# A change to a kernel

A Trainium2 kernel in raw Bass. Each change is traced through the code before it is run; then its result is given, and at the end why.

## The inputs

From the reference program:

~~~python
D_MODEL = 1024
BATCH = 1
SEQ = 512
DEPTH = 2
CTX_LEN = 256
GRID_W = 64
HEAD_DIM = 64
N_HEADS_A = 8
N_KV_A = 2
N_HEADS_B = 8
N_KV_B = 2
WINDOW = 128
BLOCK = 128
D_FF = -(-8 * D_MODEL // (3 * 256)) * 256
ROPE_THETA = 10000.0
NORM_EPS = 1e-6
NEG_INF = -1e30
Q_A = N_HEADS_A * HEAD_DIM
KV_A = N_KV_A * HEAD_DIM
Q_B = N_HEADS_B * HEAD_DIM
KV_B = N_KV_B * HEAD_DIM
IN_SIZES = (Q_A, KV_A, KV_A, Q_B, KV_B, KV_B, D_MODEL, D_MODEL)
IN_COLS = Q_A + 2 * KV_A + Q_B + 2 * KV_B + 2 * D_MODEL
ROPE_BASE = 10000.0
RW_HEADS = 4
RW_HEAD_DIM = 64
RW_DIM = RW_HEADS * RW_HEAD_DIM
RW_DECAY_RANK = 32
RW_A_RANK = 32
RW_V_RANK = 32
RW_GATE_RANK = 64
RW_GN_EPS = 64e-5
RW_IN = 3 * RW_DIM + RW_DECAY_RANK + RW_A_RANK + RW_GATE_RANK
RET_HEADS = 4
RET_HEAD_DIM = 64
RET_DIM = RET_HEADS * RET_HEAD_DIM
RET_CHUNK = 128
RET_IN = 4 * RET_DIM
MLA_HEADS = 8
MLA_NOPE = 64
MLA_ROPE = 32
MLA_V = 64
MLA_Q_RANK = 384
MLA_KV_RANK = 256
MLA_DIM = MLA_HEADS * MLA_V
ATTN_BLOCK = 128
def setup_inputs(seed=0):
    out = dict(first_inputs(seed))
    for name, value in second_inputs(seed + 1).items():
        if name != "x":
            out[name + "_2"] = value
    return out
def setup_inputs(seed=0):
    import zlib
    import numpy as np
    out = dict(_drawn_inputs(seed))
    spreads = {}
    factors = {'b_ada': 2.802,
     'norm1_g': 8.0,
     'norm2_g': 4.044,
     'q_norm_g': 8.0,
     'k_norm_g': 8.0,
     'sink_a': 8.0,
     'rw_w2_2': 3.706,
     'rw_a0_2': 3.879,
     'rw_k_k_2': 3.875,
     'rw_gn_w_2': 2.873,
     'rw_gn_b_2': 8.0,
     'rw_v0_2': 200.0,
     'mla_q_norm_2': 7.486,
     'mla_kv_norm_2': 4.463,
     'rw_v1_2': 8.0,
     'rw_v2_2': 8.0}
    for name, (base, spread) in spreads.items():
        noise = np.random.default_rng([zlib.crc32(name.encode()), seed]).standard_normal(out[name].shape)
        drawn = base * np.exp(spread * noise) if base else spread * noise
        out[name] = jnp.asarray(drawn.astype(out[name].dtype))
    for name, factor in factors.items():
        out[name] = (out[name] * factor).astype(out[name].dtype)
    return out
~~~

## The kernel

This version passes the check below. Parts that the changes do not touch are left out, as marked.

~~~python
from contextlib import ExitStack
import numpy as np
import concourse.bass as bass
from concourse import mybir
F32 = mybir.dt.float32
F32R = mybir.dt.float32r
I32 = mybir.dt.int32
ALU = mybir.AluOpType
ACT = mybir.ActivationFunctionType
AX_X = mybir.AxisListType.X
P = 128
D = 1024
KD = D // P
S = 512
C = 256
T = S + C
DEPTH = 2
HD = 64
# ... lines 19 to 23 left out
EPS = 1e-6
NEG = -1e30
BANK = 512
UNIT = 1024
RING = 4
SPLIT = 2
Z_KA, Z_VA, Z_KB, Z_VB, Z_QA, Z_QB, Z_GA, Z_GB = 0, 1, 2, 3, 4, 8, 12, 20
# ... lines 31 to 53 left out
    at = 0
# ... lines 55 to 86 left out
        for part in range(2):
# ... lines 88 to 126 left out
    before = i[:, None] < i[None, :]
# ... lines 128 to 137 left out
    before, after = np.where(i[None, :] >= i[:, None], 0.0, NEG), np.where(i[None, :] <= i[:, None], 0.0, NEG)
# ... lines 139 to 169 left out
    at, where, rows = 0, {}, []
# ... lines 171 to 175 left out
class Count:
    def __init__(self, sem):
        self.sem, self.base = sem, 0
    def at(self, n):
        return self.base + n
class Chain:
    def __init__(self, sem):
        self.sem, self.base, self.step, self.loop = sem, 0, 0, None
    def link(self, engine, ins):
        self.step += 1
        ins.then_inc(self.sem, 1)
        value = self.base + self.step
        engine.wait_ge(self.sem, value if self.loop is None else self.loop + value)
    def enter(self, i, per):
        self.base, self.step = self.base + self.step, 0
        self.loop, self.per = i * per, per
    def leave(self, times):
        assert self.step == self.per, (self.step, self.per)
        self.base, self.step, self.loop = self.base + times * self.per, 0, None
class Gemm:
    def __init__(self, tiles, body, units, parts, segs):
        self.tiles, self.body, self.units, self.parts, self.segs = tiles, body, units, parts, segs
        self.turns = (tiles - 2) // body if (tiles - 2) // body >= 2 else 0
def for_tiles(engine, g, emit, chain=None, links=0):
# ... lines 200 to 209 left out
def build(nc, dram, where, where1, where2, n_units):
    with ExitStack() as ctx:
        def count(name):
            return Count(ctx.enter_context(nc.semaphore(name)))
# ... lines 214 to 216 left out
        def at(name, shape, offset=None, dt=F32):
            if offset is None:
                offset = place["end"]
                place["end"] += -(-4 * int(np.prod(shape[1:])) // 32) * 32
            return nc.alloc_sbuf_tensor_at(name, shape, dt, offset=offset, align_bytes=32), offset
        ring, _ = at("ring", [P, RING, UNIT])
        xL, _ = at("xL", [P, KD, S])
        xC, _ = at("xC", [P, KD, C])
        hL, h_at = at("hL", [P, KD, S])
        hC, _ = at("hC", [P, KD, C])
        low, _ = at("low", [P, KD * T], h_at, F32R)
        high, high_at = at("high", [P, KD * T], None, F32R)
        arena, arena_at = at("arena", [P, Z_TILES * T])
        arena_r, _ = at("arena_r", [P, Z_TILES * T], arena_at, F32R)
        small, _ = at("small", [P, sum(n for _, n in where.values())])
        const, _ = at("const", [P, sum(n for _, n in where1.values())])
        mod, _ = at("mod", [P, 48, 2])
        gain, _ = at("gain", [P, 2, KD, 2])
        csil, _ = at("csil", [P, KD, 2])
        cond, _ = at("cond", [P, KD, 4], None, F32R)
        eps, _ = at("eps", [P, 2])
        stat, _ = at("stat", [P, 32])
        neg_sink, _ = at("neg_sink", [P, 8])
        decay_end, _ = at("decay_end", [P, 2, S // CHUNK])
        tmp, _ = at("tmp", [P, 2, T])
        work, work_at = at("work", [P, 2, T])
        rstd, _ = at("rstd", [P, 2, T])
        vtok, _ = at("vtok", [P, T // P, 2 * P])
        w_high, _ = at("w_high", [P, SPLIT, UNIT], work_at, F32R)
# ... lines 246 to 248 left out
        ada_high, _ = at("ada_high", [P, ADA_SPLIT, UNIT], h_at, F32R)
        ada_low, _ = at("ada_low", [P, ADA_SPLIT, UNIT], high_at, F32R)
        inverses, _ = at("inverses", [P, 4, 2, 4, CHUNK], high_at)
        related, _ = at("related", [P, 4, 4, CHUNK], high_at + 8192)
        end_mix, _ = at("end_mix", [P, 4, 4, 2, CHUNK], high_at + 12288)
        states, _ = at("states", [P, S // CHUNK, 2, CHUNK], high_at + 20480)
        early, _ = at("early", [P, 4, 4, CHUNK], h_at)
        reads, _ = at("reads", [P, 4, 4, CHUNK], h_at + 4096)
        start_mix, _ = at("start_mix", [P, 4, 4, 2, CHUNK], h_at + 8192)
        ps = ctx.enter_context(nc.psum_tensor("ps", [P, 8 * BANK], F32))
# ... lines 259 to 269 left out
        values_in = count("values_in")
        left_v = count("left_psum_v")
        left_s = count("left_psum_s")
        act_ready = count("act_ready")
        vec_ready = count("vec_ready")
        pe_ready = count("pe_ready")
        pe_second = count("pe_second")
        pool_ready = count("pool_ready")
        act_second = count("act_second")
        chain_v, chain_s, chain_g = chain("chain_v"), chain("chain_s"), chain("chain_g")
# ... lines 280 to 282 left out
        def col(name, n=0, w=1):
            at, _ = where[name]
            return small[:, at + n:at + n + w]
        def con(name):
            at, n = where1[name]
            return const[:, at:at + n]
        def bank(n, w=BANK):
            return ps[:, n * BANK:n * BANK + w]
        stream = {"used": 0, "sent": 0, "split": 0}
        def load_units(sync, upto):
# ... lines 293 to 301 left out
            turns = n // RING if first >= RING and n // RING >= 2 else 0
# ... lines 303 to 309 left out
        def wait_unit(pe, u, turns=0, i=None):
            value = 16 * (u // RING + 1)
            pe.wait_ge(landed[u % RING].sem, value if i is None else i * (16 * turns) + value)
        def split_unit(act, dve, v, c, i, turns, w_high=w_high, w_low=w_low, SPLIT=SPLIT):
            slot, place = (stream["split"] + c) % SPLIT, (stream["used"] + c) % RING
            if act:
                wait_unit(act, stream["used"] + c, turns, i)
                if i is not None or stream["split"] + c >= SPLIT:
                    act.wait_ge(split_used.sem, v + (stream["split"] + 1 - SPLIT))
                act.activation(w_high[:, slot, :], ring[:, place, :], ACT.Copy).then_inc(unit_high.sem, 1)
            if dve:
                dve.wait_ge(unit_high.sem, v + (stream["split"] + 1))
# ... lines 322 to 334 left out
                    dve.wait_ge(high_ready.sem, high_ready.at(k + 1))
                    for src, hi, lo in parts:
                        ins = dve.tensor_tensor(lo, src, hi.bitcast(F32), ALU.subtract)
                    ins.then_inc(low_ready.sem, 1)
        def split_ahead(act, dve, g, t, c, i):
            for j in range(2, 2 + g.units):
# ... lines 341 to 347 stand in the diff
                    pe.wait_ge(left_v.sem, t + (left_v.base - 1))
                if i is not None or left_s.base:
                    pe.wait_ge(left_s.sem, t + (left_s.base - 1) if g.on_scalar else left_s.base)
                seen = set()
                for p, part in enumerate(g.parts):
                    for n, (unit, kt, k) in enumerate(part):
                        v = g.first + c * g.units + unit
                        if v not in seen:
                            seen.add(v)
# ... lines 357 to 359 left out
                        slot = (stream["split"] + v) % SPLIT
                        hi_w, lo_w = (w[:, slot, kt * P:kt * P + P] for w in (w_high, w_low))
                        products = [(w, x) for w, x in ((hi_w, 1), (hi_w, 2), (lo_w, 1))]
                        for m, (w, x) in enumerate(products):
                            for s, width in g.segs:
                                mm = pe.matmul(bank(4 * (c % 2) + 2 * p + s, width), w, g.split[k][s][x],
                                               start=(n == 0 and m == 0), stop=(n == len(part) - 1 and m == 2))
                        last_of_unit = not any(q[0] == unit for q in part[n + 1:]) and not any(
# ... lines 368 to 373 stand in the diff
        def finish_gemm(g):
            left_v.base += g.tiles
            if g.on_scalar:
                left_s.base += g.tiles
        def squares(act, t, segs):
            if t >= 2:
                act.wait_ge(squares_sum.sem, squares_sum.at(t - 1))
            for at, w, x in segs:
                ins = act.activation(tmp[:, 1 if t == 0 else 0, at:at + w], x[:, t, :], ACT.Square)
            ins.then_inc(squares_in.sem, 1)
        def sum_squares(pool, total):
            for t in range(1, KD):
# ... lines 386 to 388 left out
                pool.tensor_tensor(tmp[:, 1, 0:total], tmp[:, 1, 0:total], tmp[:, 0, 0:total],
                                   ALU.add).then_inc(squares_sum.sem, 1)
# ... lines 391 to 401 left out
        def split_h(both, L, Cc):
            return [[(L[:, k, :], hiL[:, k, :], loL[:, k, :])] +
                    ([(Cc[:, k, :], hiC[:, k, :], loC[:, k, :])] if both else []) for k in range(KD)]
# ... lines 405 to 418 left out
        with nc.Block() as block:
            @block.sync
            def _(sync):
                sync.dma_start(small[:, :], dram["small"]).then_inc(params_in.sem, 16)
                sync.dma_start(const[:, :], dram["const1"]).then_inc(params_in.sem, 16)
                sync.dma_start(csil[:, :, :], dram["cond"]).then_inc(params_in.sem, 16)
                load_units(sync, RING)
                sync.dma_start(xL[:, :, :], dram["x"]).then_inc(tokens_in.sem, 16)
                sync.dma_start(xC[:, :, :], dram["ctx"]).then_inc(tokens_in.sem, 16)
                sync.wait_ge(params_in.sem, 48)
            @block.vector
            def _(dve):
                dve.memset(eps[:, 0:1], EPS).then_inc(left_v.sem, 1)
                dve.memset(eps[:, 1:2], 64e-5).then_inc(left_v.sem, 1)
                dve.wait_ge(high_ready.sem, 1)
                dve.tensor_tensor(cond[:, :, 2:4], csil[:, :, :], cond[:, :, 0:2].bitcast(F32), ALU.subtract)
            @block.scalar
            def _(act):
                act.wait_ge(params_in.sem, 48)
                act.activation(csil[:, :, :], csil[:, :, :], ACT.Silu).then_inc(left_s.sem, 1)
                act.wait_ge(left_s.sem, 1)
                act.activation(cond[:, :, 0:2], csil[:, :, :], ACT.Copy).then_inc(high_ready.sem, 1)
        left_v.base, left_s.base, high_ready.base, params_in.base = 2, 1, 1, 48
        def adaln(l):
            blocks = 6 * D // BANK
            per = D // (2 * P)
# ... lines 445 to 447 left out
            turns = blocks // 2 - 1
            places = ada_high, ada_low, ADA_SPLIT
            def splits(act, dve):
                engine = act or dve
# ... lines 452 to 467 left out
            with nc.Block() as block:
                def take(b, c):
                    nc.vector.wait_ge(split_used.sem, b * per + (stream["split"] + per))
                    nc.vector.tensor_copy(arena[0:4, bass.ds(b * BANK, BANK)],
                                          ps[0:4, c * BANK:c * BANK + BANK]).then_inc(left_v.sem, 1)
                @block.sync
                def _(sync):
                    load_units(sync, stream["used"] + total + RING)
                @block.tensor
                def _(pe):
                    with pe.Fori(0, blocks // 2) as i:
                        for c in range(2):
                            pe.wait_ge(left_v.sem, i * 2 + (left_v.base - 1 + c))
                            for n in range(per):
                                pe.wait_ge(unit_free.sem, i * ahead + (stream["used"] + c * per + n + 1))
# ... lines 483 to 490 left out
                    pe.wait_ge(left_v.sem, left_v.at(blocks))
# ... lines 492 to 494 left out
                    mm.then_inc(pe_ready.sem, 1)
                @block.scalar
                def _(act):
                    splits(act, None)
                if l == 0:
                    @block.gpsimd
                    def _(pool):
                        sum_squares(pool, T)
                @block.vector
                def _(dve):
                    splits(None, dve)
                    dve.wait_ge(pe_ready.sem, pe_ready.at(1))
# ... lines 507 to 525 left out
        def inverse_root(dve, r, mean, offset, t):
            chain_v.link(dve, dve.scalar_tensor_tensor(t, mean, offset, r, ALU.add, ALU.mult))
            chain_v.link(dve, dve.scalar_tensor_tensor(t, t, -0.5, r, ALU.mult, ALU.mult))
            chain_v.link(dve, dve.scalar_tensor_tensor(r, t, 1.5, r, ALU.add, ALU.mult))
        def norm(gain_of, again):
            with nc.Block() as block:
                @block.tensor
                def _(pe):
                    pe.matmul(bank(0), con("mean_all"), tmp[:, 1, 0:S], start=True, stop=True).then_inc(pe_ready.sem, 1)
                @block.scalar
                def _(act):
                    act.wait_ge(pe_ready.sem, pe_ready.at(1))
                    act.activation(rstd[:, 0, 0:S], bank(0), ACT.Abs_reciprocal_sqrt, bias=eps[:, 0:1]).then_inc(act_ready.sem, 1)
                    for t in range(KD if again else 0):
                        act.wait_ge(vec_ready.sem, vec_ready.at(t + 1))
                        squares(act, t, stream_segs(False))
                @block.vector
                def _(dve):
                    dve.wait_ge(act_ready.sem, act_ready.at(1))
                    inverse_root(dve, rstd[:, 0, 0:S], bank(0), EPS, rstd[:, 1, 0:S])
                    for k in range(KD):
                        dve.scalar_tensor_tensor(xL[:, k, :], xL[:, k, :], gain_of(k), rstd[:, 0, 0:S],
                                                 ALU.mult, ALU.mult).then_inc(vec_ready.sem, 1)
                if again:
                    @block.gpsimd
                    def _(pool):
                        sum_squares(pool, S)
# ... lines 553 to 557 left out
        class Norm:
            def __init__(self, both, gain_of, shift_of=None):
                self.both, self.gain_of, self.shift_of = both, gain_of, shift_of
                self.total = T if both else S
                self.mean = ps[:, 6 * BANK:6 * BANK + self.total]
                self.segs = [(0, S, xL, hL)] + ([(S, C, xC, hC)] if both else [])
            def tensor(self, pe):
                for s, (at, w, x, h) in enumerate(self.segs):
                    mm = pe.matmul(bank(6 + s, w), con("mean_all"), tmp[:, 1, at:at + w], start=True, stop=True)
                mm.then_inc(pe_ready.sem, 1)
            def scalar(self, act, gemms):
                act.wait_ge(pe_ready.sem, pe_ready.at(1))
                act.activation(tmp[:, 0, 0:self.total], self.mean, ACT.Abs_reciprocal_sqrt,
                               bias=eps[:, 0:1]).then_inc(act_ready.sem, 1)
# ... lines 572 to 586 left out
            def gpsimd(self, pool):
                for k in self.pools:
                    for s, (at, w, x, h) in enumerate(self.segs):
                        ins = pool.tensor_scalar(h[:, k, :], x[:, k, :], self.gain_of(k, s), None, ALU.mult)
                chain_g.link(pool, ins)
                pool.wait_ge(vec_ready.sem, vec_ready.at(1))
                for k in self.pools:
                    for s, (at, w, x, h) in enumerate(self.segs):
                        ins = pool.tensor_tensor(h[:, k, :], h[:, k, :], tmp[:, 0, at:at + w], ALU.mult)
                    ins.then_inc(pool_ready.sem, 1)
            def vector(self, dve, gemms):
                def product(k):
# ... lines 599 to 601 left out
                    ins.then_inc(vec_ready.sem, 1)
                dve.wait_ge(act_ready.sem, act_ready.at(1))
# ... lines 604 to 606 left out
                for k, parts in enumerate(gemms[0].split):
# ... lines 608 to 610 left out
                    for s, (src, hi, lo) in enumerate(parts):
                        if self.shift_of:
                            ins = dve.scalar_tensor_tensor(lo, src, self.shift_of(k, s), hi.bitcast(F32),
                                                           ALU.add, ALU.subtract)
                        else:
                            ins = dve.tensor_tensor(lo, src, hi.bitcast(F32), ALU.subtract)
                    ins.then_inc(low_ready.sem, 1)
                    if k == 4:
                        split_unit(None, dve, 1, 1, None, 0)
            def finish(self):
                act_ready.base += 1
# ... lines 622 to 628 stand in the diff
                g.first, g.total = first, total
                first += g.tiles * g.units
            with nc.Block() as block:
                @block.sync
                def _(sync):
                    if beside:
                        beside.sync(sync)
                    load_units(sync, stream["used"] + total + RING)
                saved = left_v.base, left_s.base
                @block.tensor
                def _(pe):
# ... lines 640 to 646 stand in the diff
                def _(dve):
                    if normed:
                        normed.vector(dve, gemms)
                    else:
                        split_first(None, dve, gemms)
                    for g in gemms:
# ... lines 653 to 658 stand in the diff
                @block.scalar
                def _(act):
                    if normed:
                        normed.scalar(act, gemms)
                    else:
                        split_first(act, None, gemms)
                    for g in gemms:
                        def emit(t, c, i):
# ... lines 667 to 672 stand in the diff
                    if beside:
                        beside.scalar(act)
                if beside or normed:
                    @block.gpsimd
                    def _(pool):
                        if normed:
# ... lines 679 to 684 stand in the diff
                        sum_squares(pool, T if len(gemms[0].segs) == 2 else S)
                    finish_gemm(gemms[0])
                    finish_squares()
            if normed:
                normed.finish()
            stream["used"] += total
            stream["split"] += total
            high_ready.base += len(gemms[0].split)
            low_ready.base += len(gemms[0].split)
        class ToZ:
            links, sums = 0, False
            def vector(self, dve, g, t, c):
                wait_tile(dve, g, t)
                dve.tensor_copy(g.zL[:, bass.ds(t + g.z0, 1), 0:S].rearrange("p a t -> p (a t)"),
                                bank(4 * (c % 2))).then_inc(left_v.sem, 1)
            def scalar(self, act, g, t, c):
                if g.on_scalar:
                    wait_tile(act, g, t)
                    act.activation(z[:, bass.ds(t + g.z0, 1), S:T].rearrange("p a t -> p (a t)"),
                                   bank(4 * (c % 2) + 1, C), ACT.Copy).then_inc(left_s.sem, 1)
        def input_projection(l, normed):
# ... lines 706 to 804 stand in the diff
        turned = at("turned", [P, 2, 2, T], high_at + 4 * 4 * T)[0]
        def attention(pairs, scale):
            n = len(pairs)
            T_AT, O_AT = 2048, 3584
            def scores_at(i, e):
                return e * 1024 + (i % 2 * BANK if pairs[i]["keys"] <= BANK else 0)
# ... lines 811 to 816 left out
            with nc.Block() as block:
                @block.tensor
                def _(pe):
# ... lines 820 to 845 left out
                    def values(j):
# ... lines 847 to 864 left out
                def _(dve):
                    def maxima(i):
                        pair = pairs[i]
                        st, keys = stat[:, 8 * (i % 4):8 * (i % 4) + 8], pair["keys"]
                        for e in range(2):
                            dve.wait_ge(scores_in.sem, scores_in.at(2 * i + e + 1))
                            part = ps[:, scores_at(i, e):scores_at(i, e) + keys]
# ... lines 872 to 877 left out
                                dve.tensor_scalar(st[:, 2 + e:3 + e], st[:, e:e + 1], -scale, pair["sink"][e][1],
                                                  ALU.mult, ALU.min).then_inc(max_out.sem, 1)
# ... lines 880 to 891 left out
                    def heads(j):
# ... lines 893 to 902 left out
                def _(act):
                    def copy(j, e):
# ... lines 905 to 908 left out
                        act.activation(turned[:, j % 2, e, 0:keys], ps[:, turned_at(j, e):turned_at(j, e) + keys],
                                       ACT.Copy).then_inc(turned_out.sem, 1)
# ... lines 911 to 927 left out
                            copy(i - 1, 1)
            for c, m in ((scores_in, 2), (max_out, 2), (exp_out, 2), (probs_out, 2), (turned_in, 2), (turned_out, 2),
                         (heads_in, 1), (heads_out, 1)):
                c.base += m * n
        def pairs1(l):
            pairs, own = [], []
# ... lines 934 to 940 stand in the diff
                    near = [m for m in (n - 1, n) if m >= 0]
                    after = [n + 1] if n + 1 < S // P else []
                    w = len(near) * P
                    scores = [[(z[r, Z_QA + pair, n * P:n * P + P], z[r, Z_KA, near[0] * P:near[0] * P + w], 0, w),
                               (z[r, Z_QA + pair, n * P:n * P + P], z[r, Z_KA, S:T], w, C)] +
                              [(z[r, Z_QA + pair, n * P:n * P + P], z[r, Z_KA, m * P:m * P + P], w + C, P) for m in after]
# ... lines 947 to 951 left out
                                  "values": [v_of(0, e, near + ctx_tiles + after) for e in range(2)]})
# ... lines 953 to 961 left out
                                    "values": [v_of(branch, e, ctx_tiles) for e in range(2)]})
            return pairs + own
        class Merge:
            links, sums = 1, False
            def scalar(self, act, g, t, c):
                width = S + C * (len(g.segs) - 1)
# ... lines 968 to 970 left out
                ins.then_inc(act_ready.sem, 1)
            def vector(self, dve, g, t, c):
                wait_tile(dve, g, t)
                dve.wait_ge(act_ready.sem, t + act_ready.at(1))
                dve.wait_ge(left_v.sem, t + left_v.base)
# ... lines 976 to 981 left out
                width = S + C * (len(g.segs) - 1)
                gate = z[:, bass.ds(t + Z_GA, 1), 0:width].rearrange("p a t -> p (a t)")
                dve.tensor_tensor(gate, gate, tmp[:, 0, 0:width], ALU.add).then_inc(left_v.sem, 1)
        class Residual:
            links, sums = 0, True
            def __init__(self, gate):
                self.gate = gate
            def scalar(self, act, g, t, c):
                act.wait_ge(left_v.sem, left_v.at(t + 1))
                squares(act, t, stream_segs(len(g.segs) == 2))
            def vector(self, dve, g, t, c):
# ... lines 993 to 997 left out
                ins.then_inc(left_v.sem, 1)
        class Swiglu:
            links, sums = 0, False
            def scalar(self, act, g, t, c):
                wait_tile(act, g, t)
                act.wait_ge(left_v.sem, t + (left_v.base - 1))
                for s, w in g.segs:
                    ins = act.activation(tmp[:, c % 2, s * S:s * S + w], bank(4 * (c % 2) + s, w), ACT.Silu)
                ins.then_inc(left_s.sem, 1)
            def vector(self, dve, g, t, c):
                dve.wait_ge(left_s.sem, t + left_s.at(1))
# ... lines 1009 to 1011 left out
                ins.then_inc(left_v.sem, 1)
        def gemm(tiles, body, units, parts, segs, split, on_scalar=False):
# ... lines 1014 to 1016 left out
        def mlp(both, gate, normed, beside=None):
# ... lines 1018 to 1025 left out
        class Trig:
            def __init__(self):
                self.pos_i, self.pos_f, self.ang, self.turns, self.part, *self.red = (
                    arena[:, KF * S + n * S:KF * S + (n + 1) * S] for n in range(9))
                assert KF * S + 9 * S <= CONST2
# ... lines 1031 to 1033 left out
            def gpsimd(self, pool):
                two_pi = 2 * np.pi
                c1 = 6.28125
# ... lines 1037 to 1044 left out
                for inv in ("inv_ret", "inv_mla"):
                    link(pool.tensor_scalar(self.ang, self.pos_f, con2(inv), None, ALU.mult))
                    for shift in (0.0, np.pi / 2):
# ... lines 1048 to 1054 left out
                        link(pool.tensor_scalar(red, red, shift, 3.1415925, ALU.add, ALU.min))
                        pool.tensor_scalar(red, red, -3.1415925, None, ALU.max).then_inc(trig_in.sem, 1)
                        m += 1
            def scalar(self, act):
                for m, table in enumerate((sin_ret, cos_ret, sin_mla, cos_mla)):
                    act.wait_ge(trig_in.sem, trig_in.at(m + 1))
                    act.activation(table, self.red[m], ACT.Sin)
        for l in range(DEPTH):
# ... lines 1063 to 1069 stand in the diff
            act_ready.base += KD
            project([gemm(KD, 4, 1, K8, segments(both), split_h(both, z[:, Z_GA:Z_GB, 0:S], z[:, Z_GA:Z_GB, S:T]))], Residual(16))
            mlp(both, 40, Norm(both, lambda k, s: gain[:, 1, k, s:s + 1], lambda k, s: mod[:, 24 + k, s:s + 1]),
                Trig() if l == DEPTH - 1 else None)
        norm(lambda k: col("final1", k), True)
        Z2 = Z2_TILES * S
# ... lines 1076 to 1086 left out
        W_L, W_LW, W_A, W_G, W_KK, W_KP = (pair_array(n) for n in range(6))
        W_X = hC[:, 4:8, :].rearrange("p (a b) t -> p a (b t)", a=2)
        def rwkv_prepare(l):
# ... lines 1090 to 1096 left out
            with nc.Block() as block:
                @block.sync
                def _(sync):
                    load_units(sync, u0 + n_units_here + RING)
# ... lines 1101 to 1130 left out
                def _(act):
# ... lines 1132 to 1139 left out
                    if l > 0:
                        act.activation(rstd[0:RW_V, 0, 0:S], ps[0:RW_V, 6 * BANK:7 * BANK], ACT.Copy).then_inc(v_in.sem, 1)
# ... lines 1142 to 1154 left out
                    act.activation(t0, W_KK, ACT.Square).then_inc(kk_sq.sem, 1)
                    act.wait_ge(kk_root.sem, kk_root.at(2))
                    act.activation(rstd[:, :, 0:S], rstd[:, :, 0:S], ACT.Sqrt).then_inc(kk_sq.sem, 1)
# ... lines 1158 to 1161 left out
                def _(dve):
                    link = lambda ins: chain_v.link(dve, ins)
                    for m, tile in enumerate(order):
# ... lines 1165 to 1167 left out
                        dve.scalar_tensor_tensor(x, d, col(f"mu{l}", tile), x, ALU.mult,
                                                 ALU.add).then_inc(shifted.sem, 1)
# ... lines 1170 to 1230 left out
        def rwkv_scan(l):
# ... lines 1232 to 1238 left out
            part = work[:, :, 512:768].rearrange("p k (h t) -> p k h t", h=4)
# ... lines 1240 to 1262 left out
            with nc.Block() as block:
# ... lines 1264 to 1421 left out
                def _(pool):
                    for n in range(tiles):
                        pool.wait_ge(mats_out.sem, mats_out.at(3 * n + 1))
                        every = inverses[:, n].rearrange("p k h t -> p (k h) t")
                        pool.tensor_tensor(every, every, mask("eye", 8), ALU.add).then_inc(eye_out.sem, 1)
# ... lines 1427 to 1434 left out
                def _(act):
                    def part_copy(n, s):
# ... lines 1437 to 1439 left out
                        act.activation(part[:, n % 2], by_head(bank(PARTS + n % 2, 256)), ACT.Copy).then_inc(part_out.sem, 1)
                    def early_copy(n):
                        act.wait_ge(early_in.sem, early_in.at(n + 1))
                        act.activation(start_mix[:, n, :, 1, :], by_head(bank(EARLY, 256)), ACT.Copy).then_inc(early_out.sem, 1)
                    def solved(n):
# ... lines 1445 to 1447 left out
                        act.activation(uw[:, n % 2], bank(SOLVED[n]).rearrange("p (h a t) -> p h a t", h=4, a=2),
                                       ACT.Copy).then_inc(uw_out.sem, 1)
# ... lines 1450 to 1470 left out
                def _(dve):
# ... lines 1472 to 1484 left out
                    def grow(n, s):
# ... lines 1486 to 1489 left out
                        dve.tensor_tensor(inverses[:, n, 0:kinds], inverses[:, n, 0:kinds],
                                          bank(LEVELS + n % 2, kinds * 256).rearrange("p (k h t) -> p k h t", k=kinds, h=4),
                                          ALU.add).then_inc(level_out.sem, 1)
                    def step_made(n):
# ... lines 1494 to 1502 left out
                        dve.tensor_tensor(here, here, made[:, :, :, 1, :], ALU.add).then_inc(step_out.sem, 1)
                        dve.wait_ge(step_out.sem, step_out.at(n + 1))
                    def next_state(q):
                        dve.wait_ge(chain_in.sem, chain_in.at(q))
                        dve.tensor_tensor(states[:, q + 1], ps[:, CHAIN_AT:CHAIN_AT + 2 * CHUNK].rearrange("p (j t) -> p j t", j=2),
                                          end[:, q], ALU.add).then_inc(state_out.sem, 1)
# ... lines 1509 to 1535 left out
        class Rotation:
            def __init__(self, tiles, rows, rot, cos, sin, banks):
                self.tiles, self.rows, self.rot, self.cos, self.sin = tiles, rows, rot, cos, sin
                self.banks = [ps[0:rows, b * BANK:b * BANK + S] for b in banks]
# ... lines 1540 to 1550 left out
            def gpsimd(self, pool, m):
                x = self.tiles[m]
                pool.wait_ge(rot_in.sem, rot_in.at(m + 1))
                chain_g.link(pool, pool.tensor_tensor(x, x, self.cos[0:self.rows, :], ALU.mult))
                pool.wait_ge(rot_sin.sem, rot_sin.at(m + 1))
                pool.tensor_tensor(x, x, tmp[0:self.rows, m % 2, 0:S], ALU.add).then_inc(rot_out.sem, 1)
            def finish(self):
                for c in (rot_in, rot_sin, rot_out):
                    c.base += len(self.tiles)
        def rwkv_finish(l):
            rotation = Rotation([z2[:, Z2_RQ + n, :] for n in range(4)], P, con2("rot_ret"), cos_ret, sin_ret, (4, 5))
            y, centred, squares, root = W_L, W_KK, work[:, :, 0:S], rstd[:, :, 0:S]
# ... lines 1563 to 1578 left out
                def _(pool):
                    for m in range(4):
                        rotation.gpsimd(pool, m)
                @block.scalar
                def _(act):
                    act.wait_ge(fin_v.sem, fin_v.at(1))
                    act.activation(squares, centred, ACT.Square).then_inc(fin_s.sem, 1)
                    act.wait_ge(fin_p.sem, fin_p.at(2))
                    act.activation(root, two(2), ACT.Abs_reciprocal_sqrt, bias=eps[:, 1:2]).then_inc(fin_s.sem, 1)
# ... lines 1588 to 1619 left out
        class Latents:
# ... lines 1621 to 1647 left out
            def finish(self):
                for c in (lat_sq, lat_sum, lat_root):
                    c.base += 2
        def retention(l):
# ... lines 1652 to 1658 left out
            squares, root, y = work[:, :, 0:S], rstd[:, :, 0:S], tmp[:, :, 0:S]
# ... lines 1660 to 1710 left out
                def _(pool):
                    late = lambda m: m[:, :, P:S].rearrange("p j (n t) -> p j n t", t=P)
                    decay = con2("q_decay").rearrange("p (j t) -> p j t", j=2).unsqueeze(2).to_broadcast([P, 2, tiles - 1, P])
                    pool.tensor_tensor(late(q_late), late(Q), decay, ALU.mult).then_inc(ret_q.sem, 1)
# ... lines 1715 to 1790 left out
                def _(sync):
                    load_units(sync, u0 + 5 + RING)
# ... lines 1793 to 1829 left out
                def _(pool):
                    for m in range(HEADS + 1):
                        rotation.gpsimd(pool, m)
                @block.vector
                def _(dve):
                    for n in range(n_tiles):
                        if n % 2 == 0:
                            wait_up(dve, n)
                            take(n, dve.tensor_copy).then_inc(up_out_v.sem, 1)
                        if n in jobs:
                            rotation.vector(dve, jobs[n])
                    dve.wait_ge(rot_out.sem, rot_out.at(1))
                    dve.tensor_copy(k_m[NOPE:QK, 0:HEADS // 2, :], shared)
                @block.scalar
                def _(act):
                    for n in range(1, n_tiles, 2):
                        wait_up(act, n)
                        take(n, lambda out, src: act.activation(out, src, ACT.Copy)).then_inc(up_out_s.sem, 1)
                    act.wait_ge(rot_out.sem, rot_out.at(1))
                    act.activation(k_m[NOPE:QK, HEADS // 2:HEADS, :], shared, ACT.Copy)
# ... lines 1850 to 1881 left out
            def _(sync):
                sync.dma_start(dram["out"], xL[:, :, :]).then_inc(out_sent.sem, 16)
                sync.wait_ge(out_sent.sem, 16)
# ... lines 1885 to 1910 left out
~~~

## The check

Each version is built for the chip and then run in the instruction-level simulator with its race detector on. The run must end, and the outputs must be finite and agree with the reference within bounds. A version can fail by a data race, a semaphore race, a deadlock, NaN or inf, wrong values, a read of memory that it has not written, or a refusal by the build. The simulator fills memory that was never written with NaN and refuses most reads of bytes that still belong to an earlier tile.

## Change 1, to the kernel above

~~~diff
--- before.py
+++ after.py
@@ -341,7 +341,7 @@
                 if i is not None or g.first + c * g.units + j < g.total:
                     split_unit(act, dve, t * g.units + (g.first + j), g.first + c * g.units + j, i,
                                g.body * g.units // RING)
-        def gemm_tensor(pe, g):
+        def gemm_tensor(pe, g, inner=None):
             assert not g.turns or (g.body * g.units) % RING == 0
             def emit(t, c, i):
                 if i is not None or left_v.at(t) >= 2:
@@ -368,6 +368,8 @@
                             q[0] == unit for later in g.parts[p + 1:] for q in later)
                         if last_of_unit:
                             mm.then_inc(split_used.sem, 1)
+                if inner:
+                    inner.tensor_parts(pe, g.z0 + t)
             for_tiles(pe, g, emit)
         def wait_tile(engine, g, t):
             engine.wait_ge(split_used.sem, t * g.units + (stream["split"] + g.first + g.units))
@@ -622,7 +624,7 @@
                 pe_ready.base += 1
                 vec_ready.base += KD - len(self.pools)
                 pool_ready.base += len(self.pools)
-        def project(gemms, evict, normed=None, beside=None):
+        def project(gemms, evict, normed=None, beside=None, inner=None):
             total = sum(g.tiles * g.units for g in gemms)
             first = 0
             for g in gemms:
@@ -640,7 +642,7 @@
                     if normed:
                         normed.tensor(pe)
                     for g in gemms:
-                        gemm_tensor(pe, g)
+                        gemm_tensor(pe, g, inner)
                         finish_gemm(g)
                 left_v.base, left_s.base = saved
                 @block.vector
@@ -653,6 +655,8 @@
                         def emit(t, c, i):
                             split_ahead(None, dve, g, t, c, i)
                             evict.vector(dve, g, t, c)
+                            if inner:
+                                inner.vector_parts(dve, g.z0 + t)
                         for_tiles(dve, g, emit, chain_v, evict.links)
                         finish_gemm(g)
                 left_v.base, left_s.base = saved
@@ -667,6 +671,8 @@
                             split_ahead(act, None, g, t, c, i)
                             if evict.scalar:
                                 evict.scalar(act, g, t, c)
+                            if inner:
+                                inner.scalar_parts(act, g.z0 + t)
                         for_tiles(act, g, emit)
                         if not evict.sums:
                             finish_gemm(g)
@@ -679,6 +685,8 @@
                             normed.gpsimd(pool)
                         if beside:
                             beside.gpsimd(pool)
+                        if inner and inner.gpsimd:
+                            inner.gpsimd(pool)
                 if evict.sums:
                     @block.gpsimd
                     def _(pool):
@@ -706,99 +714,120 @@
             gemms = []
             for z0, tiles, both in ((Z_KA, 4, True), (Z_QA, 24, l == 0)):
                 g = Gemm(tiles, 4, 1, K8, segments(both))
-                g.split = split_h(True, hL, hC)
+                g.split, g.turns = split_h(True, hL, hC), 0
                 g.z0, g.on_scalar, g.zL = z0, both, z
                 gemms.append(g)
-            project(gemms, ToZ(), normed)
-        def heads_norm_rope(l):
-            both = l == 0
-            copies = [(v, n) for v in range(2) for n in range(T // P)]
-            normed = [(Z_KB, "kg", 0, T)] + [(Z_QB + j, "qg", 0, T if both else S) for j in range(4)]
-            turned = [Z_KA] + [Z_QA + j for j in range(4)] + [Z_KB] + [Z_QB + j for j in range(4)]
-            per = 3
-            with nc.Block() as block:
-                @block.tensor
-                def _(pe):
-                    def rotate(m):
-                        if turned[m] == Z_KB:
-                            pe.wait_ge(vec_ready.sem, vec_ready.at(len(normed)))
-                        if m >= 2:
-                            pe.wait_ge(left_v.sem, left_v.at(m - 1))
-                        pe.matmul(bank(4 + m % 2), con("rot1"), z[:, turned[m], 0:S],
-                                  start=True, stop=True).then_inc(pe_second.sem, 1)
-                    for m, (tile, g, a, b) in enumerate(normed):
-                        pe.wait_ge(act_ready.sem, act_ready.at(m + 1))
-                        if m >= 2:
-                            pe.wait_ge(vec_ready.sem, vec_ready.at(m - 1))
-                        for s, (c0, c1) in enumerate(((a, S), (S, b))):
-                            if c1 > c0:
-                                mm = pe.matmul(bank(2 * (m % 2) + s, c1 - c0), con("mean_head"),
-                                               work[:, m % 2, c0:c1], start=True, stop=True)
-                        mm.then_inc(pe_ready.sem, 1)
-                        for c in range(per * m, min(per * m + per, len(copies))):
-                            v, n = copies[c]
-                            if c >= 2:
-                                pe.wait_ge(left_s.sem, left_s.at(c - 1))
-                            pe.transpose(bank(6 + c % 2, P), z[:, (Z_VA, Z_VB)[v], n * P:n * P + P],
-                                         con("ident")).then_inc(values_in.sem, 1)
-                        rotate(m)
-                    for m in range(len(normed), len(turned)):
-                        rotate(m)
-                @block.scalar
-                def _(act):
-                    def square(m):
-                        tile, g, a, b = normed[m]
-                        if m >= 2:
-                            act.wait_ge(pe_ready.sem, pe_ready.at(m - 1))
-                        act.activation(work[:, m % 2, a:b], z[:, tile, a:b], ACT.Square).then_inc(act_ready.sem, 1)
-                    square(0)
-                    square(1)
-                    for m, (tile, g, a, b) in enumerate(normed):
-                        act.wait_ge(pe_ready.sem, pe_ready.at(m + 1))
-                        if m >= 2:
-                            act.wait_ge(vec_ready.sem, vec_ready.at(m - 1))
-                        at = 2 * (m % 2) * BANK
-                        act.activation(rstd[:, m % 2, a:b], ps[:, at:at + b - a], ACT.Abs_reciprocal_sqrt,
-                                       bias=eps[:, 0:1]).then_inc(act_second.sem, 1)
-                        if m + 2 < len(normed):
-                            square(m + 2)
-                        for c in range(per * m, min(per * m + per, len(copies))):
-                            v, n = copies[c]
-                            act.wait_ge(values_in.sem, values_in.at(c + 1))
-                            act.activation(vtok[:, n, v * P:v * P + P], bank(6 + c % 2, P), ACT.Copy).then_inc(left_s.sem, 1)
-                @block.vector
-                def _(dve):
-                    newton = hL[:, 0:3, :].rearrange("p a t -> p (a t)")
-                    dve.tensor_scalar(neg_sink[:, :], col(f"sink{l}", 0, 8), -1.0, None, ALU.mult)
-                    for m in range(len(turned)):
-                        if m < len(normed):
-                            tile, g, a, b = normed[m]
-                            dve.wait_ge(act_second.sem, act_second.at(m + 1))
-                            at = 2 * (m % 2) * BANK
-                            inverse_root(dve, rstd[:, m % 2, a:b], ps[:, at:at + b - a], EPS, newton[:, a:b])
-                            dve.scalar_tensor_tensor(z[:, tile, a:b], z[:, tile, a:b], col(f"{g}{l}"), rstd[:, m % 2, a:b],
-                                                     ALU.mult, ALU.mult).then_inc(vec_ready.sem, 1)
-                        dve.wait_ge(pe_second.sem, pe_second.at(m + 1))
-                        if m >= 2:
-                            dve.wait_ge(pool_ready.sem, pool_ready.at(m - 1))
-                        dve.tensor_tensor(tmp[:, m % 2, 0:S], bank(4 + m % 2), con("sin1"), ALU.mult).then_inc(left_v.sem, 1)
-                @block.gpsimd
-                def _(pool):
-                    for m, tile in enumerate(turned):
-                        pool.wait_ge(pe_second.sem, pe_second.at(m + 1))
-                        chain_g.link(pool, pool.tensor_tensor(z[:, tile, 0:S], z[:, tile, 0:S], con("cos1"), ALU.mult))
-                        pool.wait_ge(left_v.sem, left_v.at(m + 1))
-                        pool.tensor_tensor(z[:, tile, 0:S], z[:, tile, 0:S], tmp[:, m % 2, 0:S],
-                                           ALU.add).then_inc(pool_ready.sem, 1)
-            values_in.base += len(copies)
-            left_s.base += len(copies)
-            act_ready.base += len(normed)
-            act_second.base += len(normed)
-            pe_ready.base += len(normed)
-            vec_ready.base += len(normed)
-            pe_second.base += len(turned)
-            left_v.base += len(turned)
-            pool_ready.base += len(turned)
+            heads = Heads(l)
+            project(gemms, ToZ(), normed, inner=heads)
+            heads.finish()
+        values_turned, values_out, sq_out, mean_in, root_out, normed_out = (count(n) for n in (
+            "values_turned", "values_out", "sq_out", "mean_in", "root_out", "normed_out"))
+        turn_in, turn_sin, turn_out = (count(n) for n in ("turn_in", "turn_sin", "turn_out"))
+        class Heads:
+            sync = None
+            normed = {4: Z_KB, 9: Z_QB, 12: Z_QB + 1, 15: Z_QB + 2, 18: Z_QB + 3}
+            turned = {2: Z_KA, 6: Z_QA, 7: Z_QA + 1, 8: Z_QA + 2, 9: Z_QA + 3, 10: Z_KB,
+                      15: Z_QB, 18: Z_QB + 1, 21: Z_QB + 2, 24: Z_QB + 3}
+            values = {3: (Z_VA, 2), 4: (Z_VB, 6)}
+            SUM, TURN = 2, 6
+            def __init__(self, l):
+                self.l, self.both = l, l == 0
+                self.v0, self.s0 = left_v.base, left_s.base
+                self.square, self.root, self.part = (z[:, Z_GB + 5 + n, :] for n in range(3))
+                self.of_norm, self.of_turn = list(self.normed), list(self.turned)
+            def width(self, tile):
+                return T if self.both or tile == Z_KB else S
+            def wait_evicted(self, engine, tile):
+                engine.wait_ge(left_v.sem, self.v0 + tile + 1)
+                engine.wait_ge(left_s.sem, self.s0 + (tile + 1 if self.both else min(tile + 1, Z_QA)))
+            def tensor_parts(self, pe, t):
+                if t in self.values:
+                    tile, b = self.values[t]
+                    self.wait_evicted(pe, tile)
+                    if tile == Z_VB:
+                        pe.wait_ge(turn_sin.sem, turn_sin.at(1))
+                    for n in range(T // P):
+                        mm = pe.transpose(ps[:, b * BANK + n * P:b * BANK + n * P + P], z[:, tile, n * P:n * P + P], con("ident"))
+                    mm.then_inc(values_turned.sem, 1)
+                if t - 1 in self.normed:
+                    m = self.of_norm.index(t - 1)
+                    pe.wait_ge(sq_out.sem, sq_out.at(m + 1))
+                    if m:
+                        pe.wait_ge(normed_out.sem, normed_out.at(m))
+                    else:
+                        pe.wait_ge(values_out.sem, values_out.at(1))
+                    w = self.width(self.normed[t - 1])
+                    for c0, c1 in ((0, S), (S, w)):
+                        if c1 > c0:
+                            mm = pe.matmul(ps[:, self.SUM * BANK + c0:self.SUM * BANK + c1], con("mean_head"),
+                                           self.square[:, c0:c1], start=True, stop=True)
+                    mm.then_inc(mean_in.sem, 1)
+                if t in self.turned:
+                    m, tile = self.of_turn.index(t), self.turned[t]
+                    if tile in self.normed.values():
+                        pe.wait_ge(normed_out.sem, normed_out.at(list(self.normed.values()).index(tile) + 1))
+                    else:
+                        self.wait_evicted(pe, tile)
+                    if m >= 2:
+                        pe.wait_ge(turn_sin.sem, turn_sin.at(m - 1))
+                    if m == 1:
+                        pe.wait_ge(values_out.sem, values_out.at(2))
+                    pe.matmul(bank(self.TURN + m % 2), con("rot1"), z[:, tile, 0:S], start=True, stop=True).then_inc(turn_in.sem, 1)
+            def scalar_parts(self, act, t):
+                if t - 1 in self.values:
+                    tile, b = self.values[t - 1]
+                    act.wait_ge(values_turned.sem, values_turned.at(1 + (tile == Z_VB)))
+                    act.activation(z[:, tile, :], ps[:, b * BANK:b * BANK + T], ACT.Copy).then_inc(values_out.sem, 1)
+                if t in self.normed:
+                    m, tile = self.of_norm.index(t), self.normed[t]
+                    w = self.width(tile)
+                    self.wait_evicted(act, tile)
+                    if m:
+                        act.wait_ge(mean_in.sem, mean_in.at(m))
+                    act.activation(self.square[:, 0:w], z[:, tile, 0:w], ACT.Square).then_inc(sq_out.sem, 1)
+                if t - 2 in self.normed:
+                    m = self.of_norm.index(t - 2)
+                    w = self.width(self.normed[t - 2])
+                    act.wait_ge(mean_in.sem, mean_in.at(m + 1))
+                    if m:
+                        act.wait_ge(normed_out.sem, normed_out.at(m))
+                    act.activation(self.root[:, 0:w], ps[:, self.SUM * BANK:self.SUM * BANK + w], ACT.Abs_reciprocal_sqrt,
+                                   bias=eps[:, 0:1]).then_inc(root_out.sem, 1)
+            def vector_parts(self, dve, t):
+                link = lambda ins: chain_v.link(dve, ins)
+                if t == 1:
+                    dve.tensor_scalar(neg_sink[:, :], col(f"sink{self.l}", 0, 8), -1.0, None, ALU.mult)
+                if t - 3 in self.normed:
+                    m = self.of_norm.index(t - 3)
+                    w = self.width(self.normed[t - 3])
+                    dve.wait_ge(root_out.sem, root_out.at(m + 1))
+                    r, part = self.root[:, 0:w], self.part[:, 0:w]
+                    link(dve.scalar_tensor_tensor(part, ps[:, self.SUM * BANK:self.SUM * BANK + w], EPS, r, ALU.add, ALU.mult))
+                    link(dve.scalar_tensor_tensor(part, part, -0.5, r, ALU.mult, ALU.mult))
+                if t - 4 in self.normed:
+                    m, tile = self.of_norm.index(t - 4), self.normed[t - 4]
+                    w = self.width(tile)
+                    r, part = self.root[:, 0:w], self.part[:, 0:w]
+                    link(dve.scalar_tensor_tensor(r, part, 1.5, r, ALU.add, ALU.mult))
+                    dve.scalar_tensor_tensor(z[:, tile, 0:w], z[:, tile, 0:w], col(f"{'kg' if tile == Z_KB else 'qg'}{self.l}"), r,
+                                             ALU.mult, ALU.mult).then_inc(normed_out.sem, 1)
+                if t - 1 in self.turned:
+                    m = self.of_turn.index(t - 1)
+                    dve.wait_ge(turn_in.sem, turn_in.at(m + 1))
+                    if m >= 2:
+                        dve.wait_ge(turn_out.sem, turn_out.at(m - 1))
+                    dve.tensor_tensor(tmp[:, m % 2, 0:S], bank(self.TURN + m % 2), con("sin1"), ALU.mult).then_inc(turn_sin.sem, 1)
+            def gpsimd(self, pool):
+                for m, tile in enumerate(self.turned.values()):
+                    x = z[:, tile, 0:S]
+                    pool.wait_ge(turn_in.sem, turn_in.at(m + 1))
+                    chain_g.link(pool, pool.tensor_tensor(x, x, con("cos1"), ALU.mult))
+                    pool.wait_ge(turn_sin.sem, turn_sin.at(m + 1))
+                    pool.tensor_tensor(x, x, tmp[:, m % 2, 0:S], ALU.add).then_inc(turn_out.sem, 1)
+            def finish(self):
+                for c, n in ((values_turned, 2), (values_out, 2), (sq_out, 5), (mean_in, 5), (root_out, 5), (normed_out, 5),
+                             (turn_in, 10), (turn_sin, 10), (turn_out, 10)):
+                    c.base += n
         scores_in, max_out, exp_out, probs_out = (count(n) for n in ("scores_in", "max_out", "exp_out", "probs_out"))
         turned_in, turned_out, heads_in, heads_out = (count(n) for n in ("turned_in", "turned_out", "heads_in", "heads_out"))
         probs = at("probs", [P, 2, 2, T], high_at)[0]
@@ -934,7 +963,7 @@
             halves = (slice(0, HD), slice(HD, 2 * HD))
             ctx_tiles = [S // P, S // P + 1]
             def v_of(branch, e, tiles):
-                return [vtok[:, m, branch * P + e * HD:branch * P + e * HD + HD] for m in tiles]
+                return [z[:, (Z_VA, Z_VB)[branch], m * P + e * HD:m * P + e * HD + HD] for m in tiles]
             for pair in range(4):
                 sink = [(col(f"sink{l}", pair + 4 * e), neg_sink[:, pair + 4 * e:pair + 4 * e + 1]) for e in range(2)]
                 for n in range(S // P):
@@ -1063,7 +1092,6 @@
             both = l == 0
             adaln(l)
             input_projection(l, Norm(True, lambda k, s: gain[:, 0, k, s:s + 1], lambda k, s: mod[:, k, s:s + 1]))
-            heads_norm_rope(l)
             attention(pairs1(l), HD ** -0.5)
             project([gemm(KD, 4, 1, [[(0, k, k) for k in range(4)], [(0, 4 + k, 4 + k) for k in range(4)]],
                           segments(both), split_h(both, hL, hC))], Merge())
~~~

### Trace

1. The hunks in order.
   - `gemm_tensor` gains `inner` and calls `inner.tensor_parts(pe, g.z0 + t)` after each tile's matmuls.
   - `project` passes `inner` on. The vector, scalar and gpsimd bodies call its parts.
   - `input_projection` sets `g.turns = 0` and runs `Heads`.
   - `heads_norm_rope` is removed, with its use of `work`, `rstd`, `vtok`, `newton` and banks 0-7.
   - Nine semaphores are added. `Heads` uses z tiles 25, 26, 27 as scratch, banks 2-3 (SUM, first values), banks 6-7 (TURN, second values) and `tmp`.
   - `v_of` reads z instead of `vtok`. The layer loop drops one call.

2. Does `t` reach `Heads` as a Python integer? With `turns` 0 for both gemms, t is 0..3 and then 0..23, so `g.z0 + t` runs 0..27 in order. The body of `for_tiles` is left out, but the 4-tile gemm already has (4-2)//4 = 0 turns, so the unrolled path exists. `i` is None there, so `wait_unit` takes its absolute value. `Chain.loop` stays None, so links made outside a loop count correctly.

3. PSUM. K8 has one part, so the gemm uses banks 4*(c%2)+s: 0,1 and 4,5. `Heads` uses 2,3 and 6,7. The normalisation's mean is in 6 and 7. Can the first rotation at t=2 overwrite it early? It waits `left_v >= v0+1` and `left_s >= s0+1`. Tile 0's eviction on DVE follows `normed.vector`, and on ACT it follows `normed.scalar`. Both readers are therefore finished.

4. Early trips.
   - t=2: PE rotates tile 0 into bank 6, `turn_in` 1. DVE at t=3 reads it into tmp 0, `turn_sin` 1.
   - tmp 0 held the inverse root read by Pool. Tile 0's products needed every Pool part, so that read is over.
   - t=3: PE transposes tile 1 to columns 1024..1791 (banks 2,3) after its eviction. ACT at t=4 copies it over z tile 1 after `values_turned` 1.
   - t=4: PE waits `left_v >= v0+4` and `turn_sin` 1, then transposes tile 3 into 6,7. ACT at t=5 copies it, `values_out` 2.
   - t=5: the mean of KB waits `sq_out` 1 and `values_out` 1, so bank 2 is free.
   - t=6: rotation m=1 into bank 7 waits `values_out` 2, which also frees bank 6 for m=2 at t=7.

5. Layout of the values. The transpose of tokens n*128.. puts tokens on partitions and features at n*128+f. `v_of` reads m*P + e*HD, the same element `vtok[:, m, branch*P + e*HD]` held. The copy is 768 wide in place. PE's read is finished by `values_turned`, and both halves' evictions are finished because PE waited for both.

6. The KB norm. ACT at t=4 waits for tile 2 and writes z25 (768 wide). PE writes banks 2,3 at t=5. ACT at t=6 writes z26, `root_out` 1. DVE at t=7 waits for it, then links two steps into z27. At t=8 it links the root and scales tile 2, `normed_out` 1. The arithmetic is the old `inverse_root` in the same order. Every step that reads an earlier DVE result stands behind a link. ACT and DVE read banks 2,3 one after the other through `root_out`.

7. A middle trip, where a cycle might form.
   - At t=13 PE finishes tile 13's matmuls, whose `split_used` increment precedes the inner part. It then waits `normed_out` 2.
   - DVE produces that at t=13 (13-4=9). It needs tile 13 used, which holds, and its split of unit 15.
   - ACT's split of unit 15 needs tile 13 used, which also holds. ACT's t=12 square needed `mean_in` 2 from PE at t=10. Nothing there waits on PE's later work.
   - t=10: m=1's mean waits `normed_out` 1 (DVE t=8). The KB rotation, m=5, waits `turn_sin` 4, which DVE gives at t=9 after `turn_out` 2. Pool's m=1 needs only `turn_in` 2 and `turn_sin` 2.
   - The same offsets repeat at t=16 with `normed_out` 3 and t=19 with `normed_out` 4. This closes without a cycle.

8. Rotations.
   - QB tiles 8, 9, 10, 11 at t=15, 18, 21, 24 wait `normed_out` 2, 3, 4, 5, given by DVE at t=13, 16, 19, 22. The list indices 1..4 match.
   - Bank reuse waits `turn_sin.at(m-1)`, exactly the reader of m-2. tmp reuse waits `turn_out.at(m-1)`, Pool's use of m-2.
   - Pool multiplies a tile only after `turn_in`, so PE's read of the unrotated tile is over. For a normed tile the DVE write is ordered through `normed_out`, PE and `turn_in`.

9. Is scratch z25..z27 overwritten while live, or does it clobber something?
   - These gate tiles are written by eviction only at t=25, 26, 27.
   - The last square is read by PE at t=19. DVE's last use of root and part is at t=22.
   - In layer 0 ACT also writes columns 512.. of 26 and 27. PE waited `normed_out` 5 at t=24 before starting tiles 25 to 27, and ACT's `wait_tile` follows those tiles, so DVE's reads are ordered before it. In layer 1 only DVE writes there.
   - The next square waits `mean_in.at(m)`, and the next root waits `normed_out.at(m)`.
   - `work`, where `w_high` is live, is no longer touched. `rstd` and hL are not touched either.

10. Layer 1. Only the first gemm has `on_scalar`, so `left_s` rises by 4. `wait_evicted` uses min(tile+1, 4), which can be met. QB widths are 512, so no unwritten context columns are read. KB stays at 768, and its context part was evicted by ACT.

11. Counts. The totals are values 2 and 2, norm chain 5 each, turns 10 each, as in `finish`. `v0` and `s0` are taken before `project` changes the bases, so the `finish_gemm` calls inside do not shift them. The removed block took its increments of `left_v`, `left_s`, `act_ready` and the others away together with its base additions. Each new semaphore has one incrementing engine, so no wait can be met by a foreign increment.

12. Operands. GpSimd touches z, tmp and constants only, all SBUF, which obeys the Trainium skill's "PSUM — Partial Sum Buffer" rule that it has no access to PSUM. Each DVE operation has one PSUM input at most. Matmuls stay within a bank: 512 columns and 256 columns, or 128-column transposes. No SBUF is added. Nine semaphores are added against the 256 on the core, of which some are reserved. The full list is left out, and nothing printed suggests it is near the limit.

13. `Heads` is defined before the layer loop calls it, and its names clash with none printed. `neg_sink` is written at t=1, and its readers are in the next block, as before. The last Pool addition ends inside the block, as it did in the removed one.

14. Weighing: no fault was found. The riskiest new access is the scratch in tiles 25..27. It is closed by the wait on `normed_out` for tile `Z_QB + 3` at t=24 together with `mean_in` and `wait_tile`. The remaining risk lies in the unseen `for_tiles` and `load_units`. The forecast is that the version passes.

Verdict before the run: it passes the check (chance of passing: 85 in 100).

### Result

The version passed the check. It also gave the right result on a Trainium2 chip.

## Why change 1 passed

A near version failed with a data race:

~~~text
PsumBankConflict: PSUM bank conflict (core 0): PE WRITE(ps) and the earlier DVE READ(ps) both use PSUM bank 6, partitions 0-31, and nothing orders them: the earlier instruction is DVE instruction #111 and engine PE is only synchronized with DVE instructions through #110.
Prior Instruction I-2163 : DVE TensorTensor wait:S[turn_in]>=1 out=[dt.float32@tmp_68_set:[[1536, 128], [1, 512]]] in=[dt.float32@ps_set+3072:[[4096, 128], [1, 512]], dt.float32@const_59_set+1152:[[2304, 128], [1, 512]]] op=AluOpType.mult  update:S[turn_sin]++1
[cut]
~~~

From that version to this one:

~~~diff
--- before.py
+++ after.py
@@ -745,4 +745,6 @@
                     tile, b = self.values[t]
                     self.wait_evicted(pe, tile)
+                    if tile == Z_VB:
+                        pe.wait_ge(turn_sin.sem, turn_sin.at(1))
                     for n in range(T // P):
                         mm = pe.transpose(ps[:, b * BANK + n * P:b * BANK + n * P + P], z[:, tile, n * P:n * P + P], con("ident"))
~~~

The place that could most easily break is bank 6 at t=4. At t=2 PE writes `bank(self.TURN + m % 2)` for m=0. At t=3 DVE first runs `evict.vector`, whose copy raises `left_v` to v0+4, and only afterwards `vector_parts`, whose product reads bank 6 and raises `turn_sin` to 1. At t=4 PE transposes `Z_VB` into columns from 3072, banks 6 and 7. `wait_evicted(pe, 3)` asks of DVE only `left_v` at v0+4 (its other wait, on `left_s`, is for ACT), so it covers the eviction and not the read issued after it.

`pe.wait_ge(turn_sin.sem, turn_sin.at(1))` covers that read.

The near version lacks it. Its message names a DVE TensorTensor from `ps_set+3072` (6*512) that waits `turn_in` and updates `turn_sin`: the m=0 product. It is #111, and PE is synchronised through #110, likely tile 3's eviction copy.

The deciding rule comes from the message and from the Trainium skill's "PSUM — Partial Sum Buffer": accesses of two engines to one bank and quadrant must be ordered. A wait on one DVE instruction's semaphore does not cover the next one. The near version on a chip: not run.

The trace in hindsight. The forecast was right. Step 4 decided it: it has PE wait `left_v >= v0+4` and `turn_sin` 1 before transposing tile 3 into banks 6 and 7, the exact pair in the near version's message. It did not say that the first wait alone stops one DVE instruction short, and step 14 ranked the scratch in tiles 25..27 as the riskiest access instead. Step 2 leaned on the left-out body of `for_tiles`, and step 12 on the unprinted semaphore list. The build and the run settle both doubts, along with the one about `load_units`. The chip run gave the right result too.

To carry over. When new work is placed after an eviction in the same engine's loop and shares a PSUM bank with later PE writes, check that PE's waits cover the new work and not only the eviction, because the eviction's count is reached too early.
